# A change to a kernel

A Trainium2 kernel in Tile. Each change is traced through the code before it is run; then its result is given, and at the end why.

## The inputs

From the reference program:

~~~python
D_MODEL = 1024
BATCH = 1
SEQ = 2048
DEPTH = 1
N_META = 16
GRID_W = 64
HEAD_DIM = 64
N_Q_HEADS = 8
N_KV_HEADS = 2
GQA_GROUP = N_Q_HEADS // N_KV_HEADS
ATTN_WIDTH = N_Q_HEADS * HEAD_DIM
KV_WIDTH = N_KV_HEADS * HEAD_DIM
FOURIER_GROUPS = 8
FOURIER_GROUP_DIM = 64
FOURIER_WIDTH = FOURIER_GROUPS * FOURIER_GROUP_DIM
MIX_WIDTH = FOURIER_WIDTH + ATTN_WIDTH
IN_WIDTH = 2 * FOURIER_WIDTH + ATTN_WIDTH + 2 * KV_WIDTH + ATTN_WIDTH
SPLIT_POINTS = (FOURIER_WIDTH, 2 * FOURIER_WIDTH, 2 * FOURIER_WIDTH + ATTN_WIDTH,
                2 * FOURIER_WIDTH + ATTN_WIDTH + KV_WIDTH,
                2 * FOURIER_WIDTH + ATTN_WIDTH + 2 * KV_WIDTH)
Q_BLOCK = 128
ROPE_THETA = 10000.0
AXIS_ROT_DIM = HEAD_DIM // 2
AXIS_N_FREQ = AXIS_ROT_DIM // 2
EPS = 1e-6
CHUNK = 64
QBLK = 128
P_DIM = 256
MLA_HEADS = 8
Q_LORA = 256
KV_LORA = 128
NOPE_D = 64
ROPE_D = 32
V_D = 64
ML_HEADS = 4
ML_HD = 128
ML_W = ML_HEADS * ML_HD
CONV_K = 4
MIX_W = MLA_HEADS * V_D + ML_W
TOP_K = 2
def setup_inputs(seed=0):
    out = dict(first_inputs(seed))
    for name, value in second_inputs(seed + 1).items():
        if name != "x":
            out[name + "_2"] = value
    return out
def setup_inputs(seed=0):
    import zlib
    import numpy as np
    out = dict(_drawn_inputs(seed))
    spreads = {}
    factors = {'b_fmix': 3.063,
     'q_norm_g': 8.0,
     'k_norm_g': 8.0,
     'q_norm_g_2': 5.097,
     'kv_norm_g_2': 4.708,
     'b_igate_2': 64.0,
     'ml_skip_2': 12.637,
     'b_router_group_2': 55.755,
     'b_router_expert_2': 23.401,
     'norm_ple_g_2': 38.911,
     'conv_b_2': 6.967,
     'mh_norm_g_2': 6.497,
     'norm_ffn_g_2': 3.478}
    for name, (base, spread) in spreads.items():
        noise = np.random.default_rng([zlib.crc32(name.encode()), seed]).standard_normal(out[name].shape)
        drawn = base * np.exp(spread * noise) if base else spread * noise
        out[name] = __import__('jax').numpy.asarray(drawn.astype(out[name].dtype))
    for name, factor in factors.items():
        out[name] = (out[name] * factor).astype(out[name].dtype)
    return out
~~~

## The kernel

This version passes the check below. Parts that the changes do not touch are left out, as marked.

~~~python
import itertools
import math
from contextlib import ExitStack
import numpy as np
import concourse.bass as bass
import concourse.tile as tile
from concourse import mybir
from concourse.masks import make_identity
F32 = mybir.dt.float32
F32R = mybir.dt.float32r
BF = mybir.dt.bfloat16
I32 = mybir.dt.int32
# ... lines 13 to 15 left out
PSUM = bass.MemoryType.PSUM
# ... lines 17 to 20 left out
D = 1024
class Env:
    def __init__(self, nc, tc, dram):
        self.nc, self.tc, self.d = nc, tc, dram
        self.side = "left"
    def pool(self, name, bufs, **k):
        k.setdefault("side", self.side)
        return self.tc.tile_pool(name=name, bufs=bufs, reuse_waits="tile", **k)
    def flip(self):
        self.side = "right" if self.side == "left" else "left"
    def beside(self, gen):
        self.flip()
        next(gen)
        self.flip()
# ... lines 35 to 38 left out
    def constants(self, pool):
        nc = self.nc
        self.ident = pool.tile([128, 128], F32, name="ident")
# ... lines 42 to 48 left out
        self.cols = pool.tile([128, 3, 64], F32, name="cols")
# ... lines 50 to 52 left out
def split(e, hi, lo, src, scale=None, eng=None):
    nc = e.nc
    if scale is None:
        nc.scalar.activation(hi, src, AF.Copy)
        (eng or nc.vector).tensor_tensor(lo, src, f32(hi), op=ALU.subtract)
    else:
        nc.scalar.activation(hi, src, AF.Copy, scale=scale)
        nc.vector.scalar_tensor_tensor(lo, src, scale, f32(hi), op0=ALU.mult, op1=ALU.subtract)
# ... lines 61 to 81 left out
    return bass.AP(tensor=ap.tensor, offset=ap.offset, ap=[[0, p], [1, n]])
HEAD = 42
def phase_a(e, beside):
    nc, tc, d = e.nc, e.tc, e.d
    FIN = e.scratch("FIN", [L, 512])
    FG = e.scratch("FG", [512, S])
    AG = e.scratch("AG", [512, S])
# ... lines 89 to 93 left out
    with ExitStack() as st:
        pool = lambda n, b, **k: st.enter_context(e.pool(n, b, **k))
        cst = pool("a_cst", 1)
        wp = pool("a_w", 2)
        ld = pool("a_ld", 2)
# ... lines 99 to 101 left out
        early = st.enter_context(ExitStack())
# ... lines 103 to 106 left out
        gcol = cst.tile([128, 8], F32, name="gcol")
# ... lines 108 to 112 left out
        U = {}
# ... lines 114 to 117 left out
        def prep(t):
            n = NM if t == 16 else 128
            src = d["meta_tokens"] if t == 16 else x[t * 128:(t + 1) * 128, :]
# ... lines 121 to 127 left out
            if t == 16:
                hi, lo = mhi, mlo
            else:
# ... lines 131 to 134 left out
                hi, lo = (u[:, :, c:c + 128] for u in U[t // 4])
# ... lines 136 to 141 left out
        def qk_post(name, p, t, n, r0):
# ... lines 143 to 152 left out
            src = qn
            if t != 16:
# ... lines 155 to 166 left out
                src = t1
            pend.append((name, src, nh, n, r0))
        def qk_store():
            name, src, nh, n, r0 = pend.pop(0)
# ... lines 171 to 182 left out
        for half in range(2):
            toks = list(range(8 * half, 8 * half + 8)) + ([16] if half == 0 else [])
            for ci, (name, c0, cn) in enumerate(chunks):
                whi = wp.tile([128, 8, 512], F32R, name="whi")
                wlo = wp.tile([128, 8, 512], F32R, name="wlo")
                for k in range(8):
                    ws = ld.tile([128, 512], F32, name="ws", bufs=3)
                    nc.sync.dma_start(ws[:, :cn], w_in[k * 128:(k + 1) * 128, c0:c0 + cn])
                    split(e, whi[:, k, :cn], wlo[:, k, :cn], ws[:, :cn], gcol[:, k:k + 1])
                if name in ("fin", "kv", "q"):
                    for i, t in enumerate(toks):
                        n = NM if t == 16 else 128
                        if ci == 0:
                            ahead = toks[i + (2 if half == 0 else 4):][:1]
# ... lines 197 to 200 left out
                        if t == 16:
                            hi, lo = mhi, mlo
                        else:
                            c = (t % 4) * 128
                            hi, lo = (u[:, :, c:c + 128] for u in U[t // 4])
# ... lines 206 to 224 left out
                else:
                    dst = FG if name == "fg" else AG
                    for m in range(4):
                        for q in range(2 * half, 2 * half + 2):
# ... lines 229 to 235 left out
                            hi, lo = U[q]
# ... lines 237 to 243 left out
def rope1_table():
    rows = S // 64
# ... lines 246 to 281 left out
def fourier(e, psum, side):
    nc, d = e.nc, e.d
    FIN = e.scratch("FIN", [L, 512])
    FG = e.scratch("FG", [512, S])
    MIXT = e.scratch("MIXT", [1024, S])
    YD = e.scratch("YD", [22, 48 * 2, 512])
    with ExitStack() as st:
# ... lines 289 to 321 left out
        for c in range(4):
# ... lines 323 to 325 left out
            for k2 in range(22):
# ... lines 327 to 332 left out
                yield
            frf = fr.rearrange("p r a b -> p r (a b)")
            for q in range(4):
# ... lines 336 to 343 left out
                yield
def phase_c(e, side):
    nc, tc, d = e.nc, e.tc, e.d
    AG = e.scratch("AG", [512, S])
# ... lines 348 to 355 left out
    with ExitStack() as st:
        other = "left" if side == "right" else "right"
        near = lambda n, b, **k: st.enter_context(e.pool(n, b, side=other, **k))
        far = lambda n, b, **k: st.enter_context(e.pool(n, b, side=side, **k))
        qp = [far("c_q0", 1)]
        kp = [far("c_k0", 1)]
        ld = far("c_ld", 1)
        hd = far("c_hd", 3)
        pmx = far("c_pmx", 2, space=PSUM)
        K = {}
        Q = {}
        def load_kv(g):
            kh = kp[g].tile([128, L], F32R, name="kh")
            kl = kp[g].tile([65, L], F32R, name="kl")
            for half in range(2):
                kf = ld.tile([128, L // 2], F32, name="kf")
                c = slice(half * (L // 2), (half + 1) * (L // 2))
# ... lines 373 to 377 left out
            vf = ld.tile([128, 17, 64], F32, name="vf")
# ... lines 379 to 382 left out
            for p, sl in ((128, slice(0, 16)), (NM, slice(16, 17))):
# ... lines 384 to 389 left out
        def load_q(u):
            h, b = divmod(u, NB)
            qf = ld.tile([64, QB], F32, name="qf", bufs=2)
# ... lines 393 to 402 left out
        def max_step(u, s):
# ... lines 404 to 407 left out
            if j < 4:
                nc.tensor.matmul(p, t1[:, i * 128:(i + 1) * 128], kh[:, j * 512:(j + 1) * 512], start=True, stop=True)
                nc.vector.reduce_max(mx[:, i, j:j + 1], p, axis=AX.X)
            else:
                nc.tensor.matmul(p[:, :NM], t1[:, i * 128:(i + 1) * 128], kh[:, S:L], start=True, stop=True)
                nc.vector.reduce_max(mx[:, i, j:j + 1], p[:, :NM], axis=AX.X)
        def max_done(u):
            t1, t2, ag, mx = Q[u]
            m = hd.tile([128, 8], F32, name="m")
            nc.vector.reduce_max(m, mx, axis=AX.X)
            return m
        def max_turn(u, m):
            t2 = Q[u][1]
            p = pmx.tile([128, 512], F32, name="pmx")
            nc.tensor.transpose(p[:8, :128], m, e.ident)
# ... lines 423 to 425 left out
        NU = 8 * NB
        load_kv(0)
        load_q(0)
        yield
        for s in range(40):
            max_step(0, s)
            yield
        max_turn(0, max_done(0))
        yield
        qp.append(far("c_q1", 1))
        beside = fourier(e, lambda: pmx.tile([128, 512], F32, name="pmx"), side)
        kp.append(near("c_k1", 1))
        qp.append(near("c_q2", 1))
# ... lines 439 to 445 left out
        def scores(u, i):
# ... lines 447 to 449 left out
            p = pss.tile([128, QB], F32, name="ps")
            for j in range(QB // 512):
                c = slice(j * 512, (j + 1) * 512)
# ... lines 453 to 455 left out
            nc.scalar.activation(pe[:n], p[:n], AF.Exp, scale=0.125)
# ... lines 457 to 461 left out
        def values(u, i, between):
# ... lines 463 to 467 left out
            for j in range(QB // 512):
                if j:
                    between()
                c = slice(j * 512, (j + 1) * 512)
# ... lines 472 to 474 left out
        def finish(u):
# ... lines 476 to 478 left out
            for j, acc in enumerate(A.pop(u)):
# ... lines 480 to 490 left out
        steps = [(u, i) for u in range(NU) for i in range(17)]
        todo = []
        turn = None
        def next_max(i):
            nonlocal turn
            if todo:
                max_step(*todo.pop(0))
                if not todo:
                    turn = i + 1, u + 1, max_done(u + 1)
        for n, (u, i) in enumerate(steps):
# ... lines 501 to 508 left out
            if n >= LAG:
                values(*steps[n - LAG], lambda: next_max(i))
            if turn and i == turn[0]:
                max_turn(*turn[1:])
                turn = None
            next_max(i)
            if i >= 13 or i % 4 == 3:
                next(beside, None)
                if i >= 14:
                    next(beside, None)
        for n in range(len(steps) - LAG, len(steps)):
            values(*steps[n], lambda: None)
        for _ in beside:
            pass
def load_split(*args, **kw):
    g = split_steps(*args, **kw)
    w = next(g)
# ... lines 526 to 553 stand in the diff
        pool = lambda n, b, **k: st.enter_context(e.pool(name + n, b, **k))
        if not early:
            op, wp = pool("o", 2), pool("w", 1)
        stage = pool("st", 2)
        ld = pool("ld", 2)
        mp = [pool("m0", 1)]
        if early:
            wp = pool("w", 1)
        ps = pool("ps", 2, space=PSUM)
        M = {}
        def load(t):
            mf = ld.tile([128, 8, 128], F32, name="mf")
            nc.sync.dma_start(mf, MIX.rearrange("(k p) s -> p k s", p=128)[:, :, t * 128:(t + 1) * 128])
            M[t] = mf
        def halve(t):
            mh = mp[t > 0].tile([128, 8, 128], F32R, name="mh")
            ml = mp[t > 0].tile([128, 8, 128], F32R, name="ml")
            split(e, mh, ml, M.pop(t))
            return mh, ml
        W = []
        for j in range(2):
            W.append(load_split(e, wp, stage, w, 1024, 512, f"w{j}", c0=j * 512))
            if j == 0:
                load(0)
                first = halve(0)
        load(1)
        if early:
            yield
# ... lines 582 to 584 left out
        mp.append(pool("m1", 2))
        xp = pool("x", 2)
# ... lines 587 to 591 left out
        for t in range(16):
            r = slice(t * 128, (t + 1) * 128)
            if t and t + 1 < 16:
                load(t + 1)
            mh, ml = halve(t) if t else first
            xt = xp.tile([128, D], F32, name="xt")
            nc.sync.dma_start(xt, res[r, :])
            p = ps.tile([128, D], F32, name="p")
            for j, (wh, wl) in enumerate(W):
# ... lines 601 to 606 left out
def phase_d(e):
# ... lines 608 to 621 left out
    yield from project_out(e, MIXT, d["w_out"][0], d["x"][0], d["final_g"], "d_", post, False)
def phase_e(e, then):
# ... lines 624 to 633 left out
    with ExitStack() as st:
        pool = lambda n, b, **k: st.enter_context(e.pool(n, b, **k))
        cst = pool("e_cst", 1)
        ld = pool("e_ld", 3)
# ... lines 638 to 641 left out
        wp = pool("e_w", 1)
        pt = pool("e_pt", 2, space=PSUM)
        pm = pool("e_pm", 3, space=PSUM)
        gcol = cst.tile([128, 8], F32, name="gcol")
        nc.sync.dma_start(gcol, d["norm_mix_g_2"][0].rearrange("(k p) -> p k", p=128))
# ... lines 647 to 652 left out
        for k in range(8):
            ws = ld.tile([128, 512], F32, name="ws")
            rows = w_in[k * 128:(k + 1) * 128]
            nc.sync.dma_start(ws[:, :416], rows[:, :416])
            nc.sync.dma_start(ws[:, 416:NT], rows[:, 1440:1448])
            split(e, th[:, k], tl[:, k], ws[:, :NT], gcol[:, k:k + 1])
        fh, fl = load_split(e, wp, ld, w_in, 1024, 1024, "f", gcol, 416)
        U = {}
        GB = 256
# ... lines 662 to 668 left out
        def prep(g):
            hi = ut.tile([128, 8, GB], F32R, name="uhi")
            lo = ut.tile([128, 8, GB], F32R, name="ulo")
            for i in range(GB // 128):
                t = g * (GB // 128) + i
                xt = ld.tile([128, D], F32, name="xt", bufs=2)
# ... lines 675 to 680 left out
                c = slice(i * 128, (i + 1) * 128)
                for j in range(2):
                    p = pt.tile([128, 4, 128], F32, name="pt")
                    for a in range(4):
                        nc.tensor.transpose(p[:, a, :], xt[:, (4 * j + a) * 128:(4 * j + a + 1) * 128], e.ident)
                    split(e, hi[:, 4 * j:4 * j + 4, c], lo[:, 4 * j:4 * j + 4, c], p)
            U[g] = (hi, lo)
        prep(0)
        pend = []
        def tm_store():
            t, cn = pend.pop(0)
            c = slice(t * 128, (t + 1) * 128)
            pp = pt.tile([128, 4, 128], F32, name="pt")
            for a in range(3):
                nc.tensor.transpose(pp[:, a, :], cn[:, a * 128:(a + 1) * 128], e.ident)
            nc.tensor.transpose(pp[:72, 3, :], cn[:, 384:456], e.ident)
# ... lines 697 to 703 left out
        for g in range(NG):
            if g + 1 < NG:
                prep(g + 1)
            else:
                e.beside(then)
            hi, lo = U.pop(g)
            for i in range(GB // 128):
                t = g * (GB // 128) + i
                c = slice(i * 128, (i + 1) * 128)
                p = pm.tile([128, 512], F32, name="pm")
                for k in range(8):
                    mm3(e, p[:, :NT], (hi[:, k, c], lo[:, k, c]), (th[:, k], tl[:, k]), k == 0, k == 7)
# ... lines 716 to 728 left out
                pend.append((t, cn))
                if len(pend) > 1:
                    tm_store()
            s = slice(g * GB, (g + 1) * GB)
# ... lines 733 to 735 left out
            for m in range(8):
                p = pm.tile([128, 512], F32, name="pm")
                c = slice(m * 128, (m + 1) * 128)
                for k in range(8):
                    mm3(e, p[:, :GB], (fh[:, k, c], fl[:, k, c]), (hi[:, k], lo[:, k]), k == 0, k == 7)
                ev = wk.tile([128, GB], F32, name="ev")
                if m < 4:
                    nc.vector.tensor_copy(xm[:, m, 3:], p[:, :GB])
                    nc.sync.dma_start(XM[c, s], xm[:, m, 3:])
                    nc.scalar.activation(ev, xm[:, m, 0:GB], AF.Identity, scale=taps[:, m, 0:1], bias=taps[:, m, 4:5])
# ... lines 746 to 757 left out
def phase_r(e):
    nc, tc, d = e.nc, e.tc, e.d
    CT = e.scratch("CT", [32, S])
    ST = e.scratch("ST", [32, S])
# ... lines 762 to 766 left out
        nc.sync.dma_start(pos, bass.AP(tensor=d["positions_2"].tensor, offset=d["positions_2"].offset, ap=[[0, 16], [256, 8], [1, 256]]))
# ... lines 768 to 790 left out
def phase_f(e, then):
# ... lines 792 to 796 left out
    ST = e.scratch("ST", [32, S])
# ... lines 798 to 802 left out
    GB = 512
    with ExitStack() as st:
        pool = lambda n, b, **k: st.enter_context(e.pool(n, b, **k))
        wp = pool("f_w", 1)
        wsp = pool("f_ws", 1)
        xp = [pool("f_x0", 1)]
        X = {}
        def load(g):
            c = slice(g * GB, (g + 1) * GB)
            xf = xp[0].tile([128, 3, GB], F32, name="xf")
            nc.sync.dma_start(xf[:, 0:2, :], CQN.rearrange("(k p) s -> p k s", p=128)[:, :, c])
            nc.sync.dma_start(xf[:, 2, :], CKN[:, c])
            xh = xp[g % 2].tile([128, 3, GB], F32R, name="xh")
            xl = xp[g % 2].tile([128, 3, GB], F32R, name="xl")
            split(e, xh, xl, xf)
            X[g] = xh, xl
        wq = [wp.tile([128, 2, 8, 128], F32R, name="wqh"), wp.tile([128, 2, 8, 128], F32R, name="wql")]
        wk_ = [wp.tile([128, 512], F32R, name="wkh"), wp.tile([128, 512], F32R, name="wkl")]
        wv = [wp.tile([128, 512], F32R, name="wvh"), wp.tile([128, 512], F32R, name="wvl")]
        for k in range(2):
            ws = wsp.tile([128, 768], F32, name="ws")
# ... lines 824 to 832 left out
        for k in range(2):
            ws = wsp.tile([128, 768], F32, name="ws")
# ... lines 835 to 843 left out
        ld = pool("f_ld", 2)
        wk = pool("f_wk", 2)
        ps = pool("f_ps", 6, space=PSUM)
        e.stage = ld
        for g in range(S // GB):
# ... lines 849 to 872 left out
            rows = lambda T: T.rearrange("(m p) s -> p m s", p=128)[:, :, c]
# ... lines 874 to 900 left out
def phase_g(e, then):
# ... lines 902 to 910 left out
    NU = 8 * NB
# ... lines 912 to 914 left out
    with ExitStack() as st:
# ... lines 916 to 925 left out
        late, early, neg = mrow[:, 0:128], mrow[:, 128:256], mrow[:, 256:320]
# ... lines 927 to 990 left out
        ld = top("g_ld", 1)
# ... lines 992 to 998 left out
        def max_step(u, s):
            i, k0, n, last = s
# ... lines 1001 to 1020 left out
        def scores(u, i):
            ka, kb, vh, vl = K[u // NB]
            t1, t2, t3, mx = Q[u]
            c0 = first_col(u, i)
            k = slice(i * 128, (i + 1) * 128)
            diag = i * 128 >= (u % NB) * QB
            p = pss.tile([128, QB], F32, name="ps")
# ... lines 1028 to 1043 left out
        def values(u, i):
# ... lines 1045 to 1048 left out
            c0 = first_col(u, i)
# ... lines 1050 to 1065 left out
        LEAD = 22
        REST = 20
        steps = [(u, i) for u in range(NU) for i in range(nkt(u))]
        queue = [(u, s) for u in range(NU) for s in max_steps(u)]
        beside = mlstm(e, top, lambda: pmx.tile([128, 512], F32, name="pmx"), len(steps) + LEAD - REST)
# ... lines 1071 to 1080 left out
        for n in range(-LEAD, len(steps) + LAG):
# ... lines 1082 to 1091 left out
            if beside and next(beside, True):
                beside = None
# ... lines 1094 to 1098 left out
NC = S // CL
def gates(e, pool):
# ... lines 1101 to 1106 left out
    ps = pool("hg_ps", 1, space=PSUM)
# ... lines 1108 to 1164 left out
    nc.scalar.activation(y, cm, AF.Exp, scale=-1.0, bias=mp)
# ... lines 1166 to 1175 left out
def mlstm(e, pool, psum, steps):
# ... lines 1177 to 1185 left out
    xp = pool("h_x", 3)
# ... lines 1187 to 1204 left out
    def load(x):
        ci, h0 = x
        t0 = ci * CL
        xm = xp.tile([128, 2, CL], F32, name="xm")
        xc = xp.tile([128, 2, CL], F32, name="xc")
        for T, w in ((XM, xm), (XC, xc)):
            nc.sync.dma_start(w, T[h0 * 128:(h0 + 2) * 128].rearrange("(h p) s -> p h s", p=128)[:, :, t0:t0 + CL])
        negm = xp.tile([128, 2, CL], F32, name="negm", bufs=2)
        wint = xp.tile([128, 2, CL], F32, name="wint", bufs=2)
        for T, w in ((MR, negm), (WI, wint)):
            nc.sync.dma_start(w, bass.AP(tensor=T.tensor, offset=T.offset + (h0 * NC + ci) * CL, ap=[[0, 128], [NC * CL, 2], [1, CL]]))
        R[x] = (xc, xm, negm, wint)
# ... lines 1217 to 1239 left out
    def turn(x):
        ci, h0 = x
        xc, xm, w, qs, ks, qw = R[x]
        p = pj()
        for i in range(2):
            nc.tensor.matmul(p[:, 0, i], xm[:, i], wm[:, 2, h0 + i, :], start=True, stop=True)
        for i in range(2):
            nc.tensor.transpose(p[:, 1, i], ks[:, i], e.ident)
        v1 = wk.tile([128, 2, 130], F32, name="v1")
        nc.gpsimd.memset(v1[:, :, 128:130], 1.0)
        nc.scalar.activation(v1[:, :, :128], p[:, 0], AF.Copy)
        kw = wk.tile([128, 2, CL], F32, name="kw")
        c = h0 * NC + ci
        ws = e.cols[:, 1, c:c + NC + 1:NC]
        V.tensor_mul(kw, p[:, 1], ws[:, :, None].to_broadcast([128, 2, CL]))
        R[x] = (xc, w, qs, ks, qw, v1, kw)
# ... lines 1256 to 1328 left out
    stages = (load, decay, project, turn, weigh, combine, divide, update, spread, norm, gate)
    after = (0, 3, 6, 8, 10, 12, 13, 14, 15, 17, 19)
    items = [(ci, h0) for ci in range(NC) for h0 in (0, 2)]
    plan = {}
    for k, x in enumerate(items):
        for f, a in zip(stages, after):
            plan.setdefault(k * (steps - 21) // len(items) + a, []).append((f, x))
    for n in range(max(plan) + 1):
        for f, x in plan.get(n, []):
            f(x)
        yield
def phase_i(e, route):
# ... lines 1341 to 1347 left out
    def post(wk, sm, pt, gb):
# ... lines 1349 to 1353 left out
        split(e, wr[:, :, :36], wr[:, :, 64:100], wf)
# ... lines 1355 to 1357 left out
        HH, HT = {}, {}
        e.psum = lambda: pt.tile([128, 4, 128], F32, name="pt").rearrange("p a b -> p (a b)")
        def turn(t):
            if t % 2 == 0:
                HT[0] = [wk.tile([128, 8, 256], F32R, name="hT" + n, bufs=1) for n in "hl"]
            h = HH.pop(t)
            c = slice((t % 2) * 128, (t % 2) * 128 + 128)
            for j in range(2):
                p = pt.tile([128, 4, 128], F32, name="pt")
                for i in range(4):
                    k = 4 * j + i
                    nc.tensor.transpose(p[:, i, :], h[:, k * 128:(k + 1) * 128], e.ident)
                split(e, HT[0][0][:, 4 * j:4 * j + 4, c], HT[0][1][:, 4 * j:4 * j + 4, c], p)
        def logits(t):
            hi, lo = HT[0]
            p = pt.tile([128, 4, 128], F32, name="pt").rearrange("p a b -> p (a b)")[:, :256]
            for k in range(8):
                full = lambda: nc.tensor.matmul(p[:100], wr[:, k], hi[:, k], start=k == 0, stop=k == 7)
                part = lambda: nc.tensor.matmul(p[:36], wr[:, k, :36], lo[:, k], start=False, stop=False)
# ... lines 1377 to 1382 left out
        def run(t, r, y):
# ... lines 1384 to 1392 left out
            if t > 0:
                turn(t - 1)
            if t and t % 2 == 0:
                logits(t - 2)
            if t in (1, 8, 16):
                e.beside(route)
        return run
    yield from project_out(e, MIX2, d["w_o_2"][0], X1, d["norm_ffn_g_2"], "i_", post, True)
def phase_j(e, keep):
# ... lines 1402 to 1405 left out
    T = 8
    pers = keep.enter_context(tc.tile_pool(name="pers", bufs=1, side=e.side))
# ... lines 1408 to 1411 left out
    e.tok = pers.tile([128, 2, 32], I32, name="tok")
    e.dst = pers.tile([128, 2, 32], I32, name="dst")
    e.tok2 = pers.tile([128, 16], I32, name="tok2")
    e.cnt = pers.tile([128, 32], F32, name="cnt")
    with ExitStack() as st:
        pool = lambda n, b, **k: st.enter_context(e.pool(n, b, **k))
        sb = pool("j_sb", 1)
        wk = pool("j_wk", 4)
        ps = pool("j_ps", 1, space=PSUM)
        f = lambda name, *shape, dt=F32: sb.tile([128] + list(shape), dt, name=name)
# ... lines 1422 to 1431 left out
        U = f("U", 128, dt=BF)
        nc.gpsimd.memset(U, 1.0)
        nc.gpsimd.affine_select(out=U, in_=U, pattern=[[1, 128]], compare_op=ALU.is_gt, fill=0.0, base=0, channel_multiplier=-1)
        on = f("on", 128, dt=BF)
        nc.gpsimd.memset(on, 1.0)
        def first_max(x, n, name):
            m = f(name + "m", T)
            V.reduce_max(m, x, axis=AX.X)
# ... lines 1440 to 1445 left out
            V.tensor_reduce(i, q, axis=AX.X, op=ALU.min)
# ... lines 1447 to 1452 left out
        pl = [ps.tile([128, 64], F32, name=f"pl{q}") for q in range(2)]
# ... lines 1454 to 1456 left out
        yield
        for half in range(2):
            ht = slice(half * T, (half + 1) * T)
# ... lines 1460 to 1462 left out
            for t in range(T):
                nc.tensor.transpose(p[:, t, :], lt[:36, t * 128:(t + 1) * 128], e.ident[:36, :36])
# ... lines 1465 to 1472 left out
            V.reduce_sum(gs, gx, axis=AX.X)
# ... lines 1474 to 1494 left out
            for s, i in enumerate((i1, i2)):
# ... lines 1496 to 1512 left out
            V.reduce_sum(e.rank[:, ht], pr, axis=AX.X)
# ... lines 1514 to 1521 left out
                    nc.tensor.matmul(pl[j], ro[:, j * 128:(j + 1) * 128], rhs[:, t, s], start=half == 0 and n == 0, stop=half == 1 and n == 2 * T - 1)
            if half == 0:
                yield
        v = f("v", 2, 2, 32)
        for j in range(2):
            V.tensor_copy(v[:, j], pl[j].rearrange("p (q c) -> p q c", q=2))
        list_indices(e, sb, v, e.tok, e.dst)
# ... lines 1529 to 1556 stand in the diff
                q = pm.tile([128, 512], F32, name="q", bufs=2)
# ... lines 1558 to 1566 stand in the diff
    a = sb.tile([128, 2, n], F32, name="li_a")
    z = sb.tile([128, 2, n], F32, name="li_z")
    ti = sb.tile([128, 2, n], I32, name="li_t")
    V.scalar_tensor_tensor(a, v[:, :, 0], 64.0, v[:, :, 1], op0=ALU.mult, op1=ALU.add)
    V.tensor_scalar(z, a, 0.0, 8192.0, op0=ALU.is_equal, op1=ALU.mult)
    V.tensor_scalar(a, a, -1.0, None, op0=ALU.add)
    V.tensor_add(z, z, a)
    V.tensor_copy(dst, z)
    V.tensor_scalar(a, a, 0.0, None, op0=ALU.max)
    V.tensor_copy(ti, a)
    V.tensor_scalar(tok, ti, 1, None, op0=ALU.arith_shift_right)
KW = 2
def phase_k(e, last):
    nc, tc, d = e.nc, e.tc, e.d
    HF = e.scratch("HF", [S, D])
    Y = e.scratch("Y", [2 * S, D])
    with ExitStack() as st:
# ... lines 1584 to 1621 stand in the diff
            nc.gpsimd.indirect_dma_start(out=xr, out_offset=None, in_=HF, in_offset=bass.IndirectOffsetOnAxis(ap=tok, axis=0))
            return xr
        def scatter(y, dst):
            nc.gpsimd.indirect_dma_start(out=Y, out_offset=bass.IndirectOffsetOnAxis(ap=dst, axis=0), in_=y, in_offset=None,
                                         bounds_check=2 * S - 1, oob_is_err=False)
        def turn(xr, hi, lo):
            for j in range(2):
                p = pt.tile([128, 4, 128], F32, name="pt")
                for i in range(4):
                    k = 4 * j + i
                    nc.tensor.transpose(p[:, i, :], xr[:, k * 128:(k + 1) * 128], e.ident)
                split(e, hi(j), lo(j), p)
        def tiles1():
            return [xp.tile([128, 8, 128], F32R, name="x" + h) for h in "hl"]
        def turn1(xr, x):
            turn(xr, lambda j: x[0][:, 4 * j:4 * j + 4], lambda j: x[1][:, 4 * j:4 * j + 4])
        def turn2(xr, x2):
            for j in range(2):
                p = pt.tile([128, 4, 128], F32, name="pt")
                for i in range(4):
                    k = 4 * j + i
                    nc.tensor.transpose(p[:, i, :], xr[:, k * 128:(k + 1) * 128], e.ident)
                pv = p.rearrange("p i (e c) -> p i e c", e=2)
                h, l = (x2[:, 4 * j:4 * j + 4, :, q, :] for q in range(2))
                split(e, h, l, pv)
        def tile_s():
            return op.tile([128, 256], F32, name="sg")
        def hidden(w, x, sg, beside=lambda k: None):
            g = pg.tile([128, 512], F32, name="g1")
            for k in range(8):
                mm3(e, g, (x[0][:, k], x[1][:, k]), (w[0][:, k], w[1][:, k]), k == 0, k == 7)
                beside(k)
            nc.scalar.activation(sg, g[:, :256], AF.Silu)
            nc.vector.tensor_mul(sg, sg, g[:, 256:])
        def both(out, x, hi, lo, start, stop):
            full = lambda: nc.tensor.matmul(out, x.rearrange("p q c -> p (q c)"), hi, start=start, stop=stop)
            part = lambda: nc.tensor.matmul(out[0:64], x[:, 0], lo, start=False, stop=False)
            for f in (part, full) if stop else (full, part):
                f()
        def hidden2(w, x2, i):
            g = pg.tile([128, 512], F32, name="g2")
            for k in range(8):
                both(g, x2[:, k, i], w[0][:, k], w[1][:, k], k == 0, k == 7)
            t = op.tile([64, 512], F32, name="t2", bufs=1)
            nc.scalar.activation(t, g[64:128], AF.Copy)
            nc.vector.tensor_add(t, t, g[0:64])
            sg = op.tile([64, 256], F32, name="sg2")
            nc.scalar.activation(sg, t[:, :256], AF.Silu)
            nc.vector.tensor_mul(sg, sg, t[:, 256:])
            return sg
        def out_a(sg):
            p = pt.tile([128, 4, 128], F32, name="pt")
            for i in range(2):
                nc.tensor.transpose(p[:, i, :], sg[:, i * 128:(i + 1) * 128], e.ident)
            a = [op.tile([128, 2, 128], F32R, name="a" + n) for n in "hl"]
            split(e, a[0], a[1], p[:, 0:2])
            return a
        def out_b(w, a, dst):
            yp = py.tile([128, D], F32, name="py")
            for j in range(2):
                c = slice(j * 512, (j + 1) * 512)
                for k in range(2):
                    mm3(e, yp[:, c], (a[0][:, k], a[1][:, k]), (w[0][:, k, c], w[1][:, k, c]), k == 0, k == 1)
            y = op.tile([128, D], F32, name="y")
            nc.scalar.activation(y[:, :512], yp[:, :512], AF.Copy)
            nc.vector.tensor_copy(y[:, 512:], yp[:, 512:])
            scatter(y, dst)
        def out2_a(sg):
            p = pt.tile([128, 4, 128], F32, name="pt")
            for i in range(2):
                nc.tensor.transpose(p[:, i, :64], sg[:, i * 128:(i + 1) * 128], e.ident[:64, :64])
            a = op.tile([128, 2, 2, 64], F32R, name="a2")
            split(e, a[:, :, 0], a[:, :, 1], p[:, 0:2, :64])
            return a
        def out2_b(w, a, dst):
            yp = py.tile([128, D], F32, name="py")
            for j in range(2):
                c = slice(j * 512, (j + 1) * 512)
                for k in range(2):
                    both(yp[:, c], a[:, k], w[0][:, k, c], w[1][:, k, c], k == 0, k == 1)
            y = op.tile([64, D], F32, name="y2", bufs=1)
            nc.scalar.activation(y, yp[64:128], AF.Copy)
            nc.vector.tensor_add(y, y, yp[0:64])
            scatter(y, dst)
# ... lines 1706 to 1713 stand in the diff
        turn2(gather(e.tok2[:, 0:1], "xr2", 1), x2)
        G = {1: gather(e.tok[:, 0, 1:2], "xr")}
        RT = e.scratch("RT", [256])
        nc.sync.dma_start(RT.rearrange("(o n) -> o n", o=1), e.iota[0:1, :])
        nb = sb.tile([1, 65], I32, name="nb")
        nf = sb.tile([1, 65], F32, name="nf")
        nc.vector.tensor_scalar(nf[:, :32], e.cnt[0:1, :], 63.0, None, op0=ALU.add)
        nc.vector.reduce_max(nf[:, 32:33], nf[:, :32], axis=AX.X)
# ... lines 1722 to 1725 left out
        with tc.If(most > 1):
            with tc.For_i(0, 32) as x:
                n = nc.values_load(nb[0:1, bass.ds(x, 1)], min_val=0, max_val=17)
                with tc.For_i(1, n) as j:
                    xj = sb.tile([128, 2], F32, name="xj")
                    for i, r in enumerate((x, j)):
                        a = RT[bass.ds(r, 1)]
                        nc.sync.dma_start(xj[:, i:i + 1], bass.AP(tensor=a.tensor, offset=a.offset, ap=[[0, 128], [1, 1]]))
# ... lines 1734 to 1742 left out
                    for i in range(32):
                        ro = xp.tile([128, 128], BF, name="ro")
                        nc.vector.tensor_scalar(ro, e.iota[:, :128], rj[:, i:i + 1], None, op0=ALU.is_equal)
                        nc.tensor.matmul(p[:, 0, :2], ro, rhs[:, i], start=i == 0, stop=i == 31)
                    v = sb.tile([128, 2, 2, 1], F32, name="v")
                    nc.vector.tensor_copy(v[:, 0, :, 0], p[:, 0, :2])
                    nc.vector.tensor_copy(v[:, 1, :, 0], p[:, 0, :2])
# ... lines 1750 to 1770 stand in the diff
                if k == TURN and x < 31:
                    turn1(G[x + 1], X[x + 1])
                if k == OUT2 and second:
                    a2.append(out2_a(sg2))
# ... lines 1775 to 1810 stand in the diff
    WT = e.scratch("WT", [S, 2])
    PP = e.scratch("PP", [S, D])
    out = d["out"]
# ... lines 1814 to 1827 stand in the diff
        nc.sync.dma_start(wt, WT.rearrange("(t p) c -> p t c", p=128))
        x0 = pool("l_x0", 1)
        XT, HT = {}, {}
# ... lines 1831 to 1837 stand in the diff
        pt = pool("l_pt", 2, space=PSUM)
        pm = pool("l_pm", 1, space=PSUM)
        def head(t):
            r = slice(t * 128, (t + 1) * 128)
            x = XT.pop(t, None)
            if x is None:
                x = ld.tile([128, D], F32, name="x", bufs=4)
                (nc.gpsimd if t < 4 else nc.sync).dma_start(x, X2[r, :])
            yy = ld.tile([128, 2, D], F32, name="yy")
# ... lines 1847 to 1855 left out
        def turn(t, j):
            x = XT[t][0]
            if j == 0:
                HT[t] = [wk.tile([128, 8, 128], F32R, name=n) for n in ("hh", "hl")]
            hh, hl = HT[t]
            p = pt.tile([128, 4, 128], F32, name="pt")
            for i in range(4):
                k = 4 * j + i
                nc.tensor.transpose(p[:, i, :], x[:, k * 128:(k + 1) * 128], e.ident)
            split(e, hh[:, 4 * j:4 * j + 4], hl[:, 4 * j:4 * j + 4], p)
        for t in range(2):
            head(t)
        for j in range(2):
            turn(0, j)
        for t in range(16):
            r = slice(t * 128, (t + 1) * 128)
            hh, hl = HT.pop(t)
            x, rs = XT.pop(t)
            pp = ld.tile([128, D], F32, name="pp")
            (nc.gpsimd if t < 2 else nc.sync).dma_start(pp, PP[r, :])
            pg = pm.tile([128, D], F32, name="pg", bufs=2)
            for j in range(2):
                if t + 1 < 16:
                    turn(t + 1, j)
                o = slice(j * 512, (j + 1) * 512)
                for k in range(8):
                    mm3(e, pg[:, o], (hh[:, k], hl[:, k]), (wg[0][:, k, o], wg[1][:, k, o]), k == 0, k == 7)
            if t + 2 < 16:
                head(t + 2)
            sg = wk.tile([128, D], F32, name="sg")
            nc.scalar.activation(sg, pg, AF.Sigmoid, scale=rs)
            nc.vector.tensor_mul(sg, sg, pp)
            nc.gpsimd.tensor_tensor(sg, sg, x, op=ALU.add)
            ss = sm.tile([128, 1], F32, name="ss")
            junk = wk.tile([128, D], BF, name="junk", bufs=1)
            nc.scalar.activation(junk, sg, AF.Square, accum_out=ss)
            rstd_pow(e, ss, D)
            nc.vector.scalar_tensor_tensor(sg, sg, ss, gb, op0=ALU.mult, op1=ALU.mult)
            nc.sync.dma_start(out[0, r, :], sg)
LATE = 11
def body(e):
    tc = e.tc
    with tc.tile_pool(name="consts", bufs=1) as cp:
        e.constants(cp)
        e.flip()
        phase_r(e)
        e.flip()
        attention = phase_c(e, "left" if e.side == "right" else "right")
        phase_a(e, attention)
        e.flip()
        for _ in attention:
            pass
        for _ in phase_d(e):
            pass
        e.flip()
        with ExitStack() as st:
            route = phase_j(e, st)
            out = phase_i(e, route)
            latent = phase_g(e, out)
            heads = phase_f(e, latent)
            phase_e(e, heads)
            for rest in (heads, latent, out):
                e.flip()
# ... lines 1919 to 1933 stand in the diff
                pass
            e.flip()
            for _ in last:
                pass
def shape_constants():
    m1, m2, m3 = fourier_tables()
    return {"rope1": rope1_table(), "dft1": m1, "dft2": m2, "dft3": m3,
            "freq": np.repeat(np.array(FREQ, np.float32), 8)[:, None].copy()}
def kernel(**inputs):
# ... lines 1943 to 1946 left out
    for name, a in list(inputs.items()) + list(shape_constants().items()):
        a = np.ascontiguousarray(np.asarray(a))
        arrays["in_" + name] = a
        dram[name] = nc.dram_tensor("in_" + name, list(a.shape), mybir.dt.from_np(a.dtype), kind="ExternalInput").ap()
# ... lines 1951 to 1955 left out
~~~

## The check

Each version is built for the chip and then run in the instruction-level simulator with its race detector on. The run must end, and the outputs must be finite and agree with the reference within bounds. A version can fail by a data race, a semaphore race, a deadlock, NaN or inf, wrong values, a read of memory that it has not written, or a refusal by the build. The simulator fills memory that was never written with NaN and refuses most reads of bytes that still belong to an earlier tile. Tile gives a tile its slot at its first write; tiles of one tag take their slots in the order in which the code first writes them, while other ready work may be reordered; a deadlock over slots is found when the kernel is built.

## Change 1, to the kernel above

~~~diff
--- before.py
+++ after.py
@@ -526,28 +526,35 @@
     for _ in g:
         pass
     return w
-def split_steps(e, pool, stage, src, rows, cols, name, scale=None, c0=0, step=512, bufs=None, stage_name="ws", eng=None, ahead=0):
+def split_steps(e, pool, stage, src, rows, cols, name, scale=None, c0=0, step=512, bufs=None, stage_name="ws", eng=None):
     nc = e.nc
     nk = rows // 128
     hi = pool.tile([128, nk, cols], F32R, name=name + "h")
     lo = pool.tile([128, nk, cols], F32R, name=name + "l")
-    parts = [(k, c, min(step, cols - c)) for c in range(0, cols, step) for k in range(nk)]
-    staged = []
-    def load():
-        k, c, n = parts[len(staged)]
-        ws = stage.tile([128, step], F32, name=stage_name, bufs=bufs)
-        nc.sync.dma_start(ws[:, :n], src[k * 128:(k + 1) * 128, c0 + c:c0 + c + n])
-        staged.append(ws[:, :n])
-    for _ in range(ahead):
-        load()
     yield hi, lo
-    for i, (k, c, n) in enumerate(parts):
-        if len(staged) == i:
-            load()
-        split(e, hi[:, k, c:c + n], lo[:, k, c:c + n], staged[i], None if scale is None else scale[:, k:k + 1], eng)
-        if ahead and len(staged) < len(parts):
-            load()
-        yield
+    for c in range(0, cols, step):
+        n = min(step, cols - c)
+        for k in range(nk):
+            ws = stage.tile([128, step], F32, name=stage_name, bufs=bufs)
+            nc.sync.dma_start(ws[:, :n], src[k * 128:(k + 1) * 128, c0 + c:c0 + c + n])
+            split(e, hi[:, k, c:c + n], lo[:, k, c:c + n], ws[:, :n], None if scale is None else scale[:, k:k + 1], eng)
+            yield
+def load_raw(e, pool, src, rows, cols, name):
+    w = pool.tile([128, rows // 128, cols], F32, name=name)
+    n = max(1, 2048 // cols)
+    for k in range(0, rows // 128, n):
+        e.nc.sync.dma_start(w[:, k:k + n], src.rearrange("(k p) c -> p k c", p=128)[:, k:k + n])
+    return w
+def split_raw(e, pool, raw, name, scale=None, step=512):
+    nk, cols = raw.shape[1:]
+    hi = pool.tile([128, nk, cols], F32R, name=name + "h")
+    lo = pool.tile([128, nk, cols], F32R, name=name + "l")
+    yield hi, lo
+    for c in range(0, cols, step):
+        c = slice(c, c + step)
+        for k in range(nk):
+            split(e, hi[:, k, c], lo[:, k, c], raw[:, k, c], None if scale is None else scale[:, k:k + 1])
+            yield
 def project_out(e, MIX, w, res, g, name, post, early):
     nc, tc, d = e.nc, e.tc, e.d
     with ExitStack() as st:
@@ -1529,28 +1536,35 @@
         V.tensor_copy(e.tok2[0:64], e.tok[0:64, 1, 0:32:2])
         V.tensor_copy(e.tok2[64:128], e.tok[64:128, 1, 1:32:2])
         yield
-def embed(e, tiles, side):
+def load_embed(e, pool, tiles):
+    w = load_raw(e, pool, e.d["w_ple_2"][0], 256, 1024, "wq")
+    x = pool.tile([128, len(tiles), 256], F32, name="xq")
+    e.nc.sync.dma_start(x, e.d["p_2"][0, 0, tiles.start * 128:tiles.stop * 128].rearrange("(t p) c -> p t c", p=128))
+    return w, x
+def embed(e, tiles, loaded, side):
     with ExitStack() as st:
         pool = lambda n, b, **k: st.enter_context(e.pool(n, b, **k))
         nc, d = e.nc, e.d
         PP = e.scratch("PP", [S, D])
         wp = pool("m_w", 1)
-        ld = pool("m_ld", 3)
         wk = pool("m_wk", 2)
         pt = pool("m_pt", 2, space=PSUM, side=side)
         pm = pool("m_pm", 1, space=PSUM, side=side)
-        w = load_split(e, wp, ld, d["w_ple_2"][0], 256, 1024, "wq")
-        yield
-        def tile_of(t):
-            r = slice(t * 128, (t + 1) * 128)
-            x = ld.tile([128, 256], F32, name="x")
-            nc.sync.dma_start(x, d["p_2"][0, 0, r, :])
+        parts = split_raw(e, wp, loaded[0], "wq")
+        w = next(parts)
+        def turn(t):
             p = pt.tile([128, 2, 128], F32, name="pt")
             for i in range(2):
-                nc.tensor.transpose(p[:, i, :], x[:, i * 128:(i + 1) * 128], e.ident)
+                nc.tensor.transpose(p[:, i, :], loaded[1][:, t - tiles.start, i * 128:(i + 1) * 128], e.ident)
             h = wk.tile([128, 2, 128], F32R, name="h")
             l = wk.tile([128, 2, 128], F32R, name="l")
             split(e, h, l, p)
+            return h, l
+        x = turn(tiles[0])
+        for _ in parts:
+            pass
+        for t in tiles:
+            (h, l), x = x, turn(t + 1) if t + 1 in tiles else None
             y = wk.tile([128, D], F32, name="y")
             for j in range(2):
                 o = slice(j * 512, (j + 1) * 512)
@@ -1558,9 +1572,8 @@
                 for k in range(2):
                     mm3(e, q, (h[:, k], l[:, k]), (w[0][:, k, o], w[1][:, k, o]), k == 0, k == 1)
                 nc.scalar.activation(y[:, o], q, AF.Copy)
-            nc.sync.dma_start(PP[r, :], y)
-        for t in tiles:
-            tile_of(t)
+            nc.sync.dma_start(PP[t * 128:(t + 1) * 128, :], y)
+            yield
 def list_indices(e, sb, v, tok, dst):
     V = e.nc.vector
     n = v.shape[3]
@@ -1584,38 +1597,38 @@
         pool = lambda n, b, **k: st.enter_context(e.pool(n, b, **k))
         early = st.enter_context(ExitStack())
         far = lambda n, b: st.enter_context(e.pool(n, b, side="left" if e.side == "right" else "right"))
-        slots = [(early.enter_context(e.pool("k_w0", 1)), far("k_d0", 1))]
-        stg = early.enter_context(e.pool("k_st", 10))
-        slots.append((far("k_w1", 1), far("k_d1", 1)))
+        slots = [early.enter_context(e.pool("k_w0", 1)), far("k_w1", 1)]
+        W, WD = ([[p.tile([128, k, c], F32R, name=n + h) for h in "hl"] for p in ps]
+                 for n, k, c, ps in (("g", 8, 512, slots), ("d", 2, 1024, slots[1:] * 2)))
+        stg = early.enter_context(e.pool("k_sg", 4))
+        std = far("k_sd", 1)
         op = far("k_y", 2)
         xp = far("k_x", 2)
         sb = far("k_sb", 1)
         pt = pool("k_pt", 2, space=PSUM)
         pg = pool("k_pg", 1, space=PSUM)
         py = pool("k_py", 2, space=PSUM)
-        def stage(x, late=None):
-            w = []
-            for name, k, c in (("w_gate_e_2", 4, 256), ("w_up_e_2", 4, 256), ("w_down_e_2", 1, 1024)):
-                for h in range(2):
-                    s = late[h] if late and k == 1 else stg.tile([128, k, c], F32, name="s")
-                    nc.sync.dma_start(s, x(d[name][0]).rearrange("(k p) c -> p k c", p=128)[:, h * k:(h + 1) * k])
-                    w.append(s)
-            return w
-        def tiles(slot, which):
-            shape = ([128, 8, 512], [128, 2, 1024])[which]
-            return [slots[slot][which].tile(shape, F32R, name="gd"[which] + h) for h in "hl"]
+        def load_in(x):
+            s = [stg.tile([128, 8, 256], F32, name="sg") for _ in range(2)]
+            for to, name in zip(s, ("w_gate_e_2", "w_up_e_2")):
+                nc.sync.dma_start(to, x(d[name][0]).rearrange("(k p) c -> p k c", p=128))
+            return s
+        def load_down(x):
+            s = std.tile([128, 2, 1024], F32, name="sd")
+            nc.sync.dma_start(s, x(d["w_down_e_2"][0]).rearrange("(k p) c -> p k c", p=128))
+            return s
         def split_in(w, s):
             for i in range(2):
+                c = slice(i * 256, i * 256 + 256)
                 for k in range(0, 8, KW):
-                    c, f = slice(i * 256, i * 256 + 256), s[2 * i + k // 4][:, k % 4:k % 4 + KW]
                     k = slice(k, k + KW)
-                    split(e, w[0][:, k, c], w[1][:, k, c], f)
+                    split(e, w[0][:, k, c], w[1][:, k, c], s[i][:, k])
                     yield
         def split_down(w, s):
             for k in range(2):
                 for c in range(0, 1024, 512):
                     c = slice(c, c + 512)
-                    split(e, w[0][:, k, c], w[1][:, k, c], s[4 + k][:, 0, c], eng=nc.gpsimd)
+                    split(e, w[0][:, k, c], w[1][:, k, c], s[:, k, c], eng=nc.gpsimd)
                     yield
         def gather(tok, name, bufs=2):
             xr = xp.tile([128, D], F32, name=name, bufs=bufs)
@@ -1706,8 +1719,9 @@
         def all_of(g):
             for _ in g:
                 pass
-        ST = {0: stage(lambda t: t[0])}
-        W, WD, SG = {0: tiles(0, 0)}, {}, {}
+        SG = {}
+        ST, SD = {0: load_in(lambda t: t[0])}, {0: load_down(lambda t: t[0])}
+        ST[1] = load_in(lambda t: t[1])
         all_of(split_in(W[0], ST[0]))
         X, x2 = {0: tiles1()}, xp.tile([128, 8, 2, 2, 64], F32R, name="x2", bufs=1)
         turn1(gather(e.tok[:, 0, 0:1], "xr"), X[0])
@@ -1750,21 +1764,24 @@
                     tok = sb.tile([128, 2, 1], I32, name="tok")
                     dst = sb.tile([128, 2, 1], I32, name="dst")
                     list_indices(e, sb, v, tok, dst)
-                    sj = stage(lambda t: t[bass.ds(x, 1)].rearrange("o r c -> (o r) c"))
-                    wj, dj, tj, gj = tiles(1, 0), tiles(1, 1), tiles1(), tile_s()
-                    all_of(split_in(wj, sj))
-                    all_of(split_down(dj, sj))
+                    this = lambda t: t[bass.ds(x, 1)].rearrange("o r c -> (o r) c")
+                    all_of(split_in(W[1], load_in(this)))
+                    for k in range(2):
+                        s = xp.tile([128, D], F32, name="xr")
+                        nc.sync.dma_start(s, this(d["w_down_e_2"][0])[k * 128:(k + 1) * 128, :])
+                        split(e, WD[1][0][:, k], WD[1][1][:, k], s, eng=nc.gpsimd)
+                    tj, gj = tiles1(), tile_s()
                     turn1(gather(tok[:, 0], "xr"), tj)
-                    hidden(wj, tj, gj)
-                    out_b(dj, out_a(gj), dst[:, 0])
+                    hidden(W[1], tj, gj)
+                    out_b(WD[1], out_a(gj), dst[:, 0])
         def block(x, second):
-            steps = itertools.chain(split_down(WD[x], ST[x]), split_in(W[x + 1], ST[x + 1]) if x < 31 else ())
+            steps = itertools.chain(split_down(WD[x % 2], SD[x]), split_in(W[(x + 1) % 2], ST[x + 1]) if x < 31 else ())
             parts = lambda n: [next(steps, None) for _ in range(n)]
             if x:
                 a = out_a(SG[x - 1])
             parts(2)
             if second:
-                sg2 = hidden2(W[x], x2, x % 2)
+                sg2 = hidden2(W[x % 2], x2, x % 2)
                 parts(2)
             a2 = []
             def beside(k):
@@ -1775,36 +1792,37 @@
                 if k == TURN2 and x % 2 == 1 and x < 31:
                     turn2(G2[x // 2 + 1], x2)
                 parts(1)
-            hidden(W[x], X[x], SG[x], beside)
+            hidden(W[x % 2], X[x], SG[x], beside)
             if x:
-                out_b(WD[x - 1], a, e.dst[:, 0, x - 1:x])
+                out_b(WD[(x - 1) % 2], a, e.dst[:, 0, x - 1:x])
             parts(16)
             if second:
-                out2_b(WD[x], a2[0], e.dst[0:64, 1, x:x + 1])
+                out2_b(WD[x % 2], a2[0], e.dst[0:64, 1, x:x + 1])
             if x == 31:
-                out_b(WD[x], out_a(SG[x]), e.dst[:, 0, x:x + 1])
+                out_b(WD[x % 2], out_a(SG[x]), e.dst[:, 0, x:x + 1])
         G2 = {}
         for x in range(32):
-            if x < 31:
-                late = [xp.tile([128, 1, D], F32, name=n, bufs=b) for n, b in (("xr", 2), ("xr2", 1))] if x == 30 else None
-                ST[x + 1] = stage(lambda t: t[x + 1], late)
-                W[x + 1], X[x + 1] = tiles((x + 1) % 2, 0), tiles1()
-            else:
-                early.close()
-                next(last)
+            if x + 2 < 32:
+                ST[x + 2] = load_in(lambda t: t[x + 2])
+            if x + 1 < 32:
+                SD[x + 1] = load_down(lambda t: t[x + 1])
             if x + 2 < 32:
                 G[x + 2] = gather(e.tok[:, 0, x + 2:x + 3], "xr")
                 if x % 2 == 0:
                     G2[x // 2 + 1] = gather(e.tok2[:, x // 2 + 1:x // 2 + 2], "xr2", 1)
-            WD[x], SG[x] = tiles(x % 2, 1), tile_s()
+            if x < 31:
+                X[x + 1] = tiles1()
+            else:
+                early.close()
+                next(last)
+            SG[x] = tile_s()
             n = nc.values_load(nb[0:1, 33 + x:34 + x], min_val=0, max_val=33)
             with tc.If(n > 1) as full:
                 block(x, True)
             with full.Else():
                 block(x, False)
 TURN, OUT2, TURN2 = 2, 6, 4
-AHEAD = 4
-def phase_l(e):
+def phase_l(e, tiles):
     nc, tc, d = e.nc, e.tc, e.d
     X2 = e.scratch("X2", [S, D])
     Y = e.scratch("Y", [2 * S, D])
@@ -1814,14 +1832,11 @@
     with ExitStack() as st:
         pool = lambda n, b, **k: st.enter_context(e.pool(n, b, **k))
         wp = pool("l_w", 1)
-        stg = pool("l_st", AHEAD)
+        e.late = load_embed(e, wp, tiles)
         gcol = wp.tile([128, 8], F32, name="gcol")
         nc.sync.dma_start(gcol, d["norm_ple_g_2"][0].rearrange("(k p) -> p k", p=128))
-        parts = split_steps(e, wp, stg, d["w_ple_gate_2"][0], 1024, 1024, "wg", gcol, ahead=AHEAD)
-        wg = next(parts)
+        raw = load_raw(e, wp, d["w_ple_gate_2"][0], 1024, 1024, "wg")
         yield
-        for _ in parts:
-            pass
         gb = wp.tile([128, D], F32, name="gb")
         nc.sync.dma_start(gb, bcast_row(d["final_norm_g_2"], 128, D))
         wt = wp.tile([128, 16, 2], F32, name="wt")
@@ -1831,7 +1846,10 @@
         for t in range(2):
             XT[t] = x0.tile([128, D], F32, name=f"x{t}")
             nc.sync.dma_start(XT[t], X2[t * 128:(t + 1) * 128, :])
-        yield
+        parts = split_raw(e, pool("l_s", 1), raw, "wg", gcol)
+        wg = next(parts)
+        for _ in parts:
+            yield
         ld = pool("l_ld", 2)
         wk = pool("l_wk", 2)
         sm = pool("l_sm", 4)
@@ -1919,15 +1937,18 @@
                 for _ in rest:
                     pass
             e.flip()
-            for _ in embed(e, range(0, LATE), "right"):
-                pass
+            with e.pool("m_ld", 1) as ld:
+                for _ in embed(e, range(0, LATE), load_embed(e, ld, range(0, LATE)), "right"):
+                    pass
             for _ in route:
                 pass
             e.flip()
-            last = phase_l(e)
+            last = phase_l(e, range(LATE, 16))
             phase_k(e, last)
-            rest = embed(e, range(LATE, 16), "left")
-            e.beside(rest)
+            e.flip()
+            rest = embed(e, range(LATE, 16), e.late, "left")
+            next(rest)
+            e.flip()
             next(last)
             e.flip()
             for _ in rest:
~~~

### Trace

**Step 1. The hunks.**
- H1: `split_steps` loses `ahead`. New `load_raw` (one F32 tile, several DMAs) and `split_raw` (hi/lo tiles split from it).
- H2: new `load_embed` (tags `wq`, `xq`). `embed` drops `m_ld`, splits from `loaded[0]`, and runs `turn` one tile ahead.
- H3: `embed` yields after each store to `PP`.
- H4: `phase_k` creates `W`, `WD` once, outside all `If` blocks. `WD` uses `slots[1:] * 2`. Staging becomes `k_sg` (4 slots, tag `sg`) and `k_sd` (1 slot, tag `sd`).
- H5: prologue loads `ST[0]`, `SD[0]`, `ST[1]`.
- H6: the overflow loop writes `W[1]`, `WD[1]`, staging down weights through tag `xr`. `block` indexes `WD[x % 2]`.
- H7: the main loop prefetches `ST[x + 2]`, `SD[x + 1]`.
- H8: `phase_l` loads `e.late` and raw `wg`, splits into pool `l_s`.
- H9: `body` passes the loaded tiles and changes the flips.

**Step 2. Shapes of the new helpers (H1, H2).** For `cols = 1024`, `n = 2048 // 1024 = 2`. `wq` has 2 row blocks, so one DMA covers `[:, 0:2]`. `wg` has 8, so four DMAs cover k = 0, 2, 4, 6. `split_raw` walks c = 0, 512 and every k, which covers hi and lo fully. `xq` for `range(0, 11)` is rows 0 to 1407, and for `range(11, 16)` rows 1408 to 2047. `t - tiles.start` runs 0..10 and 0..4. All indices are inside their tiles.

**Step 3. Lookahead in `embed`.** `h` and `l` come from `wk = pool("m_wk", 2)`. On trip t, the tile for t is held while `turn(t + 1)` writes the second slot. The tile for t+2 needs the slot of t, whose matmuls come in trip t, earlier in the code. On the last trip `t + 1 in tiles` is false. Two slots are enough.

**Step 4. Where the four weight pairs live (H4).** `slots = [k_w0, k_w1]`, each with one buffer per tag.
- `W[0]`: tags `gh`, `gl` in `k_w0`. `W[1]`: the same tags in `k_w1`. Different pools, so each has its own slot.
- `slots[1:] * 2` is `[k_w1, k_w1]`. `WD[0]` is `dh`, `dl` in `k_w1`, and `WD[1]` is again `dh`, `dl` in `k_w1`, since `name=n + h` carries no index.

So two tiles of tag `dh` share the one slot of `far("k_w1", 1)`, and likewise `dl`. The old code had `k_d0` and `k_d1`, two pools, with fresh tiles per expert. Do the lifetimes of `WD[0]` and `WD[1]` overlap?

**Step 5. Accesses to `WD` in code order.**
- Overflow loop: `split(e, WD[1][0][:, k], WD[1][1][:, k], s, ...)` is the first write of `WD[1]`, followed by `out_b(WD[1], ...)`.
- `block(0)`: `split_down(WD[0], SD[0])` is the first write of `WD[0]`.
- `block(1)`: `split_down(WD[1], SD[1])` starts with `parts(2)`, and later `out_b(WD[0], a, ...)` reads `WD[0]`.
- `block(2)`: writes `WD[0]`, reads `WD[1]`.
- `block(31)`: writes `WD[1]`, reads `WD[0]` for expert 30, then `out_b(WD[1], out_a(SG[31]), ...)`.

`WD[1]` takes the `dh` slot at its first write and holds it until its last read in `block(31)`. The first write of `WD[0]` in `block(0)` needs that slot. `block(1)` reads `WD[0]`, and each block writes the `W` pair that the next one reads, so `block(31)` cannot run before `block(0)` and `block(1)`. The cycle: `block(0)` waits for the release of `WD[1]`, which waits for `block(31)`, which comes after `block(0)`. Even with the overflow loop set aside, `block(1)` writes `WD[1]` while `WD[0]` is live until `block(31)`. No schedule satisfies this with one slot.

**Step 6. The `sd` prefetch (H5, H7).** `std = far("k_sd", 1)` has one slot. `SD[0]` is written in the prologue. At x = 0 the line `SD[x + 1] = load_down(...)` stands before the `If` of `block(0)`, the only reader of `SD[0]`. The DMA into `SD[1]` needs the slot that `SD[0]`, read inside that `If`, still holds. Instructions outside an `If` are not interleaved with those inside it, and the DMA is traced ahead of the block. The same pattern recurs on every trip up to x = 30. This is a second slot cycle unless the load is moved past the block, which the printed lines do not show.

**Step 7. The `sg` ring.** Four slots. `ST[0]` takes 2, `ST[1]` takes 2. `all_of(split_in(W[0], ST[0]))` frees the first two before the overflow loop, whose `load_in(this)` uses them and frees them in the same trip. At x = 0, `ST[2]` takes the two free slots while `ST[1]` is read in `block(0)`. At x = 1, `ST[3]` takes the slots of `ST[1]`, last read in `block(0)`. The last load is `ST[31]` at x = 29, read in `block(30)`. `early.close()` at x = 31 comes after the last use of `W[0]`, in `block(30)`. This ring closes with no slot to spare.

**Step 8. Tag `xr` in the overflow loop.** `G[1]` is gathered before the loop and held until `block(0)`. That leaves one of two slots. `s` for k = 0, `s` for k = 1 and the gather each write, are read, and release in turn. The shape `[128, D]` F32 matches the tag. The `lo` half runs on GpSimd with SBUF operands only, which the Trainium skill's page "PSUM — Partial Sum Buffer" requires, since that engine has no PSUM access.

**Step 9. `phase_l` and `body` (H8, H9).** `e.late` is set in the first `next(last)` at x = 31, before `embed` reads it. `l_w` now holds raw `wq` 8 KiB, `xq` 5 KiB and raw `wg` 32 KiB per partition, in place of the 64 KiB hi/lo pair, which moves to `l_s`. The second `next(last)` opens `l_s` after the flip back, on the side of `l_w`, and the remaining splits run in the final loop over `last`. `wg` is fully split before `ld`, `wk` and the matmuls. A total cannot be formed, because tiles of other live pools sit in lines left out.

**Step 10. Space in `phase_k`.** Old: `k_w` 64, `k_d` 32, `k_st` 40, total 136 KiB. New: `k_w0` 32, `k_w1` 32 + 16, `k_sg` 32, `k_sd` 8, total 120 KiB. The phase shrinks, so a refusal for space here is not expected.

**Step 11. Weighing.** The shared `dh`/`dl` slot of steps 4 and 5 fails on every schedule, and a deadlock over slots is found when the kernel is built, before any simulation. The `sd` slot of step 6 points to the same class. A space refusal in `phase_l` is only possible. The forecast is a deadlock reported by the build.

Verdict before the run: it deadlocks (chance of passing: 4 in 100).

### Result

The version deadlocked.

~~~text
DeadlockException: Deadlock detected!
Tile xr2_29756 (needed by I-29759, InstDMACopy from kernel.py::1635) is waiting for a slot of tag 'xr2' (without tag= or offset=, a tile's tag is its name) of pool 'k_x' (bufs=1); all of that tag's slots are held by xr2_29268.
Tile xr_29176 (needed by I-28993, BassTileConditionalBlock from kernel.py::1740) is waiting for a slot of tag 'xr' (without tag= or offset=, a tile's tag is its name) of pool 'k_x' (bufs=2); only 1 of that tag's slots is held (by xr_28967), but this control-flow block can't start until as many are free as its body uses.
Tile sd_29262 (needed by I-29263, InstDMACopy from kernel.py::1618) is waiting for a slot of tag 'sd' (without tag= or offset=, a tile's tag is its name) of pool 'k_sd' (bufs=1); all of that tag's slots are held by sd_28906.
If the tiles on a line above must be live at the same time, raise bufs= for their tag or give some of them another tag.
  line 1973, in kernel: with tile.TileContext(nc) as tc:
~~~

## Trying a fix

The `If` at line 1740 is the overflow block. Its body needs two `xr` slots, and `G[1]`, gathered before it, holds one until `block(0)`, which follows it. The new `s` tiles raised the need: formerly only the body's own gather used `xr`. Step 8 took one free slot as enough. The `sd` line is `SD[1]` behind `SD[0]`, and the `xr2` line is `G2[2]` behind `G2[1]`; both holders are last read in blocks after line 1740. Staging through `xr2`, idle there, keeps the gather of `G[1]` ahead. The same slip recurs in `WD` (steps 4 and 5): two long-lived pairs with one tag, hidden here. Distinct names supply the missing slots. Moving `SD[x + 1]` behind the block puts its load where its slot becomes free.

~~~diff
--- before.py
+++ after.py
@@ -1599,6 +1599,6 @@
         far = lambda n, b: st.enter_context(e.pool(n, b, side="left" if e.side == "right" else "right"))
         slots = [early.enter_context(e.pool("k_w0", 1)), far("k_w1", 1)]
-        W, WD = ([[p.tile([128, k, c], F32R, name=n + h) for h in "hl"] for p in ps]
-                 for n, k, c, ps in (("g", 8, 512, slots), ("d", 2, 1024, slots[1:] * 2)))
+        W = [[p.tile([128, 8, 512], F32R, name="g" + h) for h in "hl"] for p in slots]
+        WD = [[slots[1].tile([128, 2, 1024], F32R, name=f"d{q}{h}") for h in "hl"] for q in range(2)]
         stg = early.enter_context(e.pool("k_sg", 4))
         std = far("k_sd", 1)
@@ -1768,5 +1768,5 @@
                     all_of(split_in(W[1], load_in(this)))
                     for k in range(2):
-                        s = xp.tile([128, D], F32, name="xr")
+                        s = xp.tile([128, D], F32, name="xr2", bufs=1)
                         nc.sync.dma_start(s, this(d["w_down_e_2"][0])[k * 128:(k + 1) * 128, :])
                         split(e, WD[1][0][:, k], WD[1][1][:, k], s, eng=nc.gpsimd)
@@ -1805,6 +1805,4 @@
             if x + 2 < 32:
                 ST[x + 2] = load_in(lambda t: t[x + 2])
-            if x + 1 < 32:
-                SD[x + 1] = load_down(lambda t: t[x + 1])
             if x + 2 < 32:
                 G[x + 2] = gather(e.tok[:, 0, x + 2:x + 3], "xr")
@@ -1822,4 +1820,6 @@
             with full.Else():
                 block(x, False)
+            if x + 1 < 32:
+                SD[x + 1] = load_down(lambda t: t[x + 1])
 TURN, OUT2, TURN2 = 2, 6, 4
 def phase_l(e, tiles):
~~~

The overflow body now needs one `xr` slot and the idle `xr2` slot. Both `WD` pairs can live together, and no `sd` load stands before the reader that frees its slot. The new names add 16 KiB, giving 136 KiB for the weight and staging pools, the old total, with 8 KiB more on the far side. The main risk is space in `phase_l`, where raw `wg` stays beside its split pair and the working pools; left-out tiles prevent a firm total. Chance of passing: 66 in 100.

The patched version passed the check.

The run confirms the three edits together; none was run alone, and the patched version was not run on a chip. It cures the slot cycle. In the overflow body both `s` tiles now share the one `xr2` slot, so the second load waits for the split of the first. `SD[x + 1]` is no longer requested ahead of `block(x)`, though its single slot was held until then.

## Why change 1 failed

The deciding rule comes from the message: here, this control-flow block cannot start until as many slots of tag `xr` are free as its body uses. A tile held across the block reduces that number. `block(0)` cannot run first to release it, since both blocks write `W[1]`. In the earlier kernel the printed lines of the body held one `xr` tile, which fitted the free slot.

On a chip. The build stops while the instructions are being ordered, so no program exists and nothing reaches a chip.

The trace in hindsight. The outcome was reached by a cause the message does not report. Steps 4, 5 and 11 decided on the shared `dh`/`dl` slot. The patched version no longer has it, and its effect alone is not run.

Step 8 is right that `G[1]` leaves one slot free, but false in taking that slot to be enough: "each write, are read, and release in turn". The block needs its slots free at entry.

Step 6 calls the `sd` wait a second slot cycle without showing one. `SD[1]` waits for `block(0)`, but `block(0)` reads only `SD[0]`, and the step names nothing that makes the block wait for the later load. The message lists the `sd` wait, and its holder is last read in `block(0)`, behind the stalled block. Whether the wait is a cycle by itself is not run, and the patched version moves that load behind the block, so the run does not show that this edit was needed.

Step 9 formed no space total, because tiles of other live pools sit in left-out lines. The sums 136 and 120 KiB of step 10 recount correctly.

To carry over. When a change adds tiles of an existing tag inside a `tc.If` or other control-flow body, or holds one more across it, count the slots the whole body uses against those free at entry, after subtracting tiles held across the block. Also check that tiles of one tag that must be live together have a slot each, by a larger `bufs` or by different names.
